# A change to a kernel

A Trainium2 kernel in raw Bass. Each change is traced through the code before it is run; then its result is given, and at the end why.

## The inputs

From the reference program:

~~~python
D_MODEL = 1024
BATCH = 1
SEQ = 128
DEPTH = 4
DEC_BATCH = 1
DEC_SEQ = 256
PAST_LEN = 128
GRID_W = 64
N_MIXERS = 3
N_LAYERS_DA = (DEPTH + 2) // 3
N_LAYERS_RWKV = (DEPTH + 1) // 3
N_LAYERS_SWA = DEPTH // 3
Q_BLOCK = 128
ROPE_BASE = 10000.0
NORM_EPS = 1e-6
D_FF = 4 * D_MODEL
NEG_INF = -1e30
DA_HEAD_DIM = 64
DA_HEADS = D_MODEL // (2 * DA_HEAD_DIM)
RWKV_HEAD = 64
RWKV_HEADS = D_MODEL // RWKV_HEAD
RWKV_DECAY_LORA = 64
RWKV_ICLR_LORA = 64
RWKV_GATE_LORA = 128
RWKV_GN_EPS = 64e-5
SWA_HEAD_DIM = 64
SWA_HEADS = D_MODEL // SWA_HEAD_DIM
SWA_KV_HEADS = SWA_HEADS // 4
SWA_GROUP = SWA_HEADS // SWA_KV_HEADS
WINDOW = 128
kernel_name = 'hybrid_diffusion_prefix_trunk_step'
f32 = jnp.float32
~~~

The reference program's inputs, by name, type and shape:

~~~text
x_prompt: float32 [1, 128, 1024]
x_sample: float32 [1, 256, 1024]
cache_da_k: float32 [1, 2, 128, 8, 128]
cache_da_v: float32 [1, 2, 128, 8, 128]
state_rwkv: float32 [1, 1, 2, 16, 64, 64]
cache_swa_k: float32 [1, 1, 128, 4, 64]
cache_swa_v: float32 [1, 1, 128, 4, 64]
c: float32 [1, 1024]
c_ctx: float32 [1024]
ada_w: float32 [4, 1024, 6144]
ada_b: float32 [4, 6144]
mlp_w1: float32 [4, 1024, 4096]
mlp_w2: float32 [4, 4096, 1024]
da_wqkv: float32 [2, 1024, 3072]
da_q_norm: float32 [2, 64]
da_k_norm: float32 [2, 64]
da_lambda: float32 [2, 4, 64]
da_subln: float32 [2, 128]
da_wo: float32 [2, 1024, 1024]
rwkv_mu: float32 [1, 6, 1024]
rwkv_wrkv: float32 [1, 3, 1024, 1024]
rwkv_w0: float32 [1, 2, 1024]
rwkv_w1: float32 [1, 2, 1024, 64]
rwkv_w2: float32 [1, 2, 64, 1024]
rwkv_a0: float32 [1, 2, 1024]
rwkv_a1: float32 [1, 2, 1024, 64]
rwkv_a2: float32 [1, 2, 64, 1024]
rwkv_g1: float32 [1, 1024, 128]
rwkv_g2: float32 [1, 128, 1024]
rwkv_k_k: float32 [1, 1024]
rwkv_k_a: float32 [1, 1024]
rwkv_r_k: float32 [1, 16, 64]
rwkv_ln_w: float32 [1, 1024]
rwkv_ln_b: float32 [1, 1024]
rwkv_wo: float32 [1, 1024, 1024]
swa_wqkv: float32 [1, 1024, 1536]
swa_q_norm: float32 [1, 64]
swa_k_norm: float32 [1, 64]
swa_sink: float32 [1, 16]
swa_wo: float32 [1, 1024, 1024]
~~~

## The kernel

This version passes the check below. Parts that the changes do not touch are left out, as marked.

~~~python
import math
from contextlib import ExitStack
import numpy as np
import concourse.bass as bass
from concourse import mybir
F32 = mybir.dt.float32
F32R = mybir.dt.float32r
ACT = mybir.ActivationFunctionType
ALU = mybir.AluOpType
AX_X = mybir.AxisListType.X
P = 128
D = 1024
KT = D // P
CTX, LAT, PAST = 128, 256, 128
TOK = CTX + LAT
# ... lines 16 to 26 left out
DECAY = math.exp(-0.5)
NEG_INF = -1e30
SCALE = HD ** -0.5
GROUPS = ((0, slice(0, CTX)), (1, slice(CTX, TOK)))
SLAB = 256
SLOTS = 4
ADA_SLOTS = 3
ADA_UNITS = 6 * D // SLAB
CONST_COLS = {}
# ... lines 36 to 89 left out
def build(nc, I, O):
    ctx = ExitStack()
    with ctx:
# ... lines 93 to 95 left out
        def sem(name):
            if name not in sems:
                sems[name] = ctx.enter_context(nc.semaphore(name))
            return sems[name]
        const = sb("const", CONST_N)
        K = {n: const[:, s] for n, s in CONST_COLS.items()}
# ... lines 102 to 108 left out
        slab = sb("slab", SLOTS, KT, SLAB)
# ... lines 110 to 119 left out
        def bank(b, *shape):
            n = int(np.prod(shape))
            v = psum[:, b, 0:n]
            return v if len(shape) == 1 else v.rearrange("p (a b) -> p a b", a=shape[0])
# ... lines 124 to 142 left out
        class Link:
# ... lines 144 to 150 left out
            def close(self):
                add(**{self.name: self.n})
# ... lines 153 to 169 left out
        def load_unit(sp, name, u):
# ... lines 171 to 174 left out
            sp.dma_start(slab[:, g % SLOTS], src(u)).then_inc(slab_ready[g % SLOTS], 16)
# ... lines 176 to 212 left out
        def ada_take(dve, layer, it):
# ... lines 214 to 216 left out
            dst = mod[:, layer, bass.ds(it * n, n), :].rearrange("p (s h) g -> p h s g", h=2)
# ... lines 218 to 227 left out
        def stat_act(act, k, squares):
            nc.scalar.activation(squares[:, k], xT[:, k], ACT.Square).then_inc(sem("sq_ready"), 1)
# ... lines 230 to 240 left out
        def norm_act(act, layer, half, out):
            norm_std(act, layer)
            act.wait_ge(sem("mod_ready"), 2 * (layer + 1))
            for k in range(KT):
                act.wait_ge(sem("xn_ready"), base("h_ready") + k + 1)
                for g, t in GROUPS:
                    ins = nc.scalar.activation(out(k, g), hT[:, k, t], ACT.Identity,
                                               scale=mod[:, layer, (3 * half + 1) * KT + k, g:g + 1],
                                               bias=mod[:, layer, 3 * half * KT + k, g:g + 1])
                ins.then_inc(sem("h_ready"), 1)
        def norm_dve(dve, link, layer=None, half=None):
# ... lines 252 to 281 left out
        def setup(following, room):
# ... lines 283 to 314 left out
            with nc.Block() as block:
# ... lines 316 to 325 left out
                def _(act):
                    for dst, s in loads:
                        act.dma_start(dst, s).then_inc(sem("rows_in"), 16)
                    for dst, s in x_loads:
                        act.dma_start(dst, s).then_inc(sem("x_in"), 16)
# ... lines 331 to 350 left out
                        nc.tensor.transpose(bank(i, n), rows[0:n, i], K["ident"][0:n, 0:n])\
# ... lines 352 to 423 left out
        def mlp(layer, following):
# ... lines 425 to 431 left out
            with nc.sbuf_tensor(f"parts{layer}", [P, 4 * KT * TOK + 6 * KT * SLAB + KT * CONDW], F32R) as parts, \
# ... lines 433 to 438 left out
                with nc.Block() as block:
                    @block.sync
                    def _(sp):
                        def quarter(i, last):
                            for r in range(UNITS):
                                if not (last and r >= SLOTS):
# ... lines 445 to 449 left out
                                    sp.dma_start(slab[:, slot], mlp_slab(layer, i + q, n)).then_inc(slab_ready[slot], 16)
# ... lines 451 to 476 left out
                                            pe.wait_ge(sem("hid_ready"), hb + k + 1 + i * KT)
# ... lines 478 to 502 left out
                    def _(act):
                        def hi(r, i):
# ... lines 505 to 507 left out
                            nc.scalar.activation(w[:, r % 2, 0], slab[:, g % SLOTS], ACT.Copy).then_inc(sem("hi_ready"), 1)
                        def hid_hi(n, i):
# ... lines 510 to 512 left out
                            nc.scalar.activation(hid[:, 0, n], hT[:, n], ACT.Square).then_inc(sem("hid_hi"), 1)
# ... lines 514 to 538 left out
                        for k in range(KT):
                            act.wait_ge(sem("h_ready"), base("h_ready") + k + 1)
                            nc.scalar.activation(h[:, 0, k], hT[:, k], ACT.Copy).then_inc(sem("h_hi"), 1)
# ... lines 542 to 555 left out
                                pool.wait_ge(sem("hid_sq"), hb + n + 1 + i * KT)
                                nc.gpsimd.tensor_tensor(hid[:, 1, n], square[:, n % 4], hid[:, 0, n].bitcast(F32), ALU.subtract)\
                                    .then_inc(sem("hid_ready"), 1)
# ... lines 559 to 569 left out
                                    dve.wait_ge(sem("hid_ready"), hb + n - 3 + i * KT)
                                nc.vector.tensor_tensor(square[:, n % 4], hT[:, n], hT[:, n], ALU.mult)\
                                    .then_inc(sem("hid_sq"), 1)
# ... lines 573 to 637 left out
        def qk_pe(pe, start, n_tiles, dst, ws):
            for n in range(n_tiles + 2):
# ... lines 640 to 656 left out
                if n >= 2:
# ... lines 658 to 660 left out
                    nc.tensor.matmul(bank(4 + m % 2, LAT), K["swap32"], dst(m)[:, CTX:TOK], start=True, stop=True)\
                        .then_inc(sem("partner"), 1)
        def qk_act(act, start, n_tiles, ws):
            runs, hb = run_after[start - 1] if start else 0, base("head_sq")
            for n in range(n_tiles + 1):
                if n < n_tiles:
                    act.wait_ge(run_done, runs + n + 1)
                    start_at(act, "head_norm", hb + n - 1)
                    nc.scalar.activation(ws["raw"][:, n % 2], bank(n % 2, TOK), ACT.Copy).then_inc(acc_taken, 1)
                    start_at(act, "head_sum", hb + n - 1)
                    act.wait_ge(acc_taken, base("acc_taken") + n + 1)
                    nc.scalar.activation(ws["sq"][:, n % 2], ws["raw"][:, n % 2], ACT.Square)\
                        .then_inc(sem("head_sq"), 1)
                if n >= 1:
# ... lines 675 to 677 left out
                    nc.scalar.activation(ws["rinv"][:, m % 2], bank(2 + m % 2, TOK), ACT.Sqrt, scale=1.0 / HD,
                                         bias=K["eps"]).then_inc(sem("head_std"), 1)
        def qk_dve(dve, link, n_tiles, dst, gain, ws):
            hb = base("head_sq")
            for n in range(n_tiles + 1):
                if n < n_tiles:
                    dve.wait_ge(sem("head_std"), hb + n + 1)
                    link(nc.vector.reciprocal(ws["rinv"][:, n % 2], ws["rinv"][:, n % 2]))
                    nc.vector.scalar_tensor_tensor(dst(n), ws["raw"][:, n % 2], gain(n), ws["rinv"][:, n % 2],
                                                   ALU.mult, ALU.mult).then_inc(sem("head_norm"), 1)
                if n >= 1:
                    m = n - 1
                    x = dst(m)[:, CTX:TOK]
                    dve.wait_ge(sem("partner"), hb + m + 1)
                    nc.vector.tensor_tensor(ws["turn"][:, m % 2], bank(4 + m % 2, LAT), K["sin"], ALU.mult)\
                        .then_inc(sem("partner_taken"), 1)
                    link(nc.vector.tensor_tensor(x, x, K["cos"], ALU.mult))
                    link(nc.vector.tensor_tensor(x, x, ws["turn"][:, m % 2], ALU.add))
        def v_pe(pe, start, units, g):
            for u in units:
                has_slab(pe, start + u)
                for t in range(TT):
                    start_at(pe, "acc_taken", base("acc_taken") + g - 1)
                    for k in range(KT):
                        mm = nc.tensor.matmul(bank(g % 2, SLAB), hT[:, k, t * P:(t + 1) * P],
                                              slab[:, (start + u) % SLOTS, k], start=k == 0, stop=k == KT - 1)
                    mm.then_inc(run_done, 1)
                    g += 1
        def v_act(act, start, units, g, v):
            runs = run_after[start - 1] if start else 0
            for i, u in enumerate(units):
                for t in range(TT):
                    act.wait_ge(run_done, runs + g + 1)
                    nc.scalar.activation(v[:, t, i * SLAB:(i + 1) * SLAB], bank(g % 2, SLAB), ACT.Copy)\
                        .then_inc(acc_taken, 1)
                    g += 1
        def turn_keys_pe(pe, kc, k, n, before):
# ... lines 715 to 717 left out
            for src, b0 in ((lambda c: kc[:, c * P:(c + 1) * P], 6), (lambda c: k[:, c, 0:CTX], 2)):
                for c in range(n):
                    mm = nc.tensor.transpose(bank(b0 + c // 4, 4, P)[:, c % 4], src(c), K["ident"])
                mm.then_inc(sem("keys_turned"), 1)
        cache_loads = [0]
        def turn_keys_act(act, k, kout, n):
            b = base("keys_turned")
            for i in range(2):
                act.wait_ge(sem("keys_turned"), b + i + 1)
                for q in range(0, n, 4):
                    m = min(4, n - q)
                    src = bank((6, 2)[i] + q // 4, m, P)
                    dst = k[:, q:q + m, TOK:TOK + PAST] if i == 0 else \
                        kout[:, q * P:(q + m) * P].rearrange("p (c t) -> p c t", c=m)
                    ins = nc.scalar.activation(dst, src, ACT.Copy)
# ... lines 733 to 737 left out
        def da(layer, following, room):
# ... lines 739 to 741 left out
            ws = {"raw": c(2, TOK), "sq": c(2, TOK), "rinv": c(2, TOK), "turn": c(2, LAT)}
# ... lines 743 to 749 left out
            def dst(n):
# ... lines 751 to 754 left out
            with nc.Block() as block:
# ... lines 756 to 763 left out
                def _(pe):
                    qk_pe(pe, start, n_tiles, dst, ws)
# ... lines 766 to 777 left out
                def _(dve):
                    link = Link(dve, "dve_step")
                    norm_dve(dve, link, layer, 0)
                    qk_dve(dve, link, n_tiles, dst, gain, ws)
                    link.close()
# ... lines 783 to 787 left out
            def keys(t):
                return (slice(0, CTX), (0,)) if t == 0 else (slice(CTX, TOK + PAST), (1, 2, 3))
            with nc.Block() as block:
                @block.tensor
                def _(pe):
                    for i in range(N + 2):
                        if i < N:
# ... lines 795 to 797 left out
                            for m in range(2):
                                r = slice(HD * m, HD * m + HD)
# ... lines 800 to 802 left out
                        if 1 <= i <= N:
# ... lines 804 to 807 left out
                            for b in range(len(vb)):
                                mm = nc.tensor.transpose(bank(4 + u % 2, TT, P)[:, b], pr[:, u % 2, b * P:(b + 1) * P],
                                                         K["ident"])
                            mm.then_inc(sem("pr_turned"), 1)
                        if i >= 2:
# ... lines 813 to 818 left out
                            for b, w in enumerate(vb):
# ... lines 820 to 824 left out
                def _(dve):
# ... lines 826 to 848 left out
                    link.close()
                @block.scalar
                def _(act):
                    for i in range(N + 2):
                        if i < N:
# ... lines 854 to 856 left out
                            for m in range(2):
                                nc.scalar.activation(probs[:, i % 2, m, 0:n], bank(2 * (i % 2) + m, n), ACT.Exp,
                                                     scale=SCALE, bias=neg[:, i % 2, 2 + m:3 + m],
                                                     accum_out=total[:, i % 2, m:m + 1]).then_inc(sem("exp_done"), 1)
                        if 1 <= i <= N:
# ... lines 862 to 865 left out
                            nc.scalar.activation(prT[:, u % 2, 0:n], bank(4 + u % 2, n), ACT.Copy)\
                                .then_inc(sem("prT_ready"), 1)
                        if i >= 2 and units[i - 2][1] == TT - 1:
                            h = units[i - 2][0]
                            act.wait_ge(sem("pv_done"), ub + i - 1)
                            nc.scalar.activation(o[:, h], bank(6 + h % 2, TOK), ACT.Copy).then_inc(sem("o_ready"), 1)
            add(unit=N, exp_done=2 * N)
            sb_ = base("o_sq")
            with nc.Block() as block:
# ... lines 875 to 878 left out
                def _(pe):
                    for h in range(KT):
                        pe.wait_ge(sem("o_sq"), sb_ + h + 1)
                        start_at(pe, "o_std", sb_ + h - 1)
                        nc.tensor.matmul(bank(2 + h % 2, TOK), K["ones"], hT[:, h], start=True, stop=True)\
# ... lines 884 to 886 left out
                def _(act):
                    for h in range(KT):
                        nc.scalar.activation(hT[:, h], o[:, h], ACT.Square).then_inc(sem("o_sq"), 1)
                    for h in range(KT):
                        act.wait_ge(sem("o_sum"), sb_ + h + 1)
                        start_at(act, "o_norm", sb_ + h - 1)
                        nc.scalar.activation(ws["rinv"][:, h % 2], bank(2 + h % 2, TOK), ACT.Sqrt, scale=1.0 / P,
                                             bias=K["eps"]).then_inc(sem("o_std"), 1)
                    wo_act(act, hT)
                @block.vector
                def _(dve):
# ... lines 898 to 903 left out
                    link.close()
# ... lines 905 to 911 left out
        def swa(layer, following, room):
# ... lines 913 to 915 left out
            ws = {"raw": c(2, TOK), "sq": c(2, TOK), "rinv": c(2, TOK), "turn": c(2, LAT)}
# ... lines 917 to 924 left out
            def dst(n):
# ... lines 926 to 929 left out
            with nc.Block() as block:
# ... lines 931 to 939 left out
                def _(pe):
                    qk_pe(pe, start, n_tiles, dst, ws)
# ... lines 942 to 945 left out
                    for i in range(2):
                        nc.tensor.matmul(bank(2 + i, TOK + PAST), K["swap64"], k[:, i], start=True, stop=True)\
                            .then_inc(sem("keys_swapped"), 1)
                @block.scalar
                def _(act):
# ... lines 951 to 958 left out
                    for i in range(2):
                        act.wait_ge(sem("keys_swapped"), i + 1)
                        nc.scalar.activation(k2[:, i], bank(2 + i, TOK + PAST), ACT.Copy)
                @block.vector
                def _(dve):
                    link = Link(dve, "dve_step")
                    norm_dve(dve, link, layer, 0)
                    qk_dve(dve, link, n_tiles, dst, gain, ws)
                    link.close()
# ... lines 968 to 974 left out
            def keys(t):
                return (slice(0, CTX), (0,)) if t == 0 else (slice(CTX, TOK + PAST), (1, 2, 3))
            with nc.Block() as block:
                @block.tensor
                def _(pe):
                    for i in range(N + 2):
                        if i < N:
# ... lines 982 to 985 left out
                            for m in range(2):
                                r = slice(HD * m, HD * m + HD)
# ... lines 988 to 991 left out
                        if 1 <= i <= N:
# ... lines 993 to 996 left out
                            for m in range(2):
                                for b in range(len(vb)):
                                    mm = nc.tensor.transpose(bank(4 + m, TT, P)[:, b],
                                                             probs[:, u % 2, m, b * P:(b + 1) * P], K["ident"])
                            mm.then_inc(sem("pr_turned"), 1)
                        if i >= 2:
# ... lines 1003 to 1009 left out
                            for m in range(2):
                                for b, w in enumerate(vb):
# ... lines 1012 to 1017 left out
                def _(dve):
# ... lines 1019 to 1049 left out
                    link.close()
                @block.scalar
                def _(act):
                    for i in range(N + 2):
                        if i < N:
# ... lines 1055 to 1058 left out
                            for m in range(2):
                                p = probs[:, i % 2, m, 0:n]
                                nc.scalar.activation(p, p, ACT.Exp, bias=x[:, 2 + m:3 + m],
                                                     accum_out=total[:, i % 2, m:m + 1]).then_inc(sem("exp_done"), 1)
                            nc.scalar.activation(total[:, i % 2, 2:4], x[:, 4:6], ACT.Exp).then_inc(sem("exp_done"), 1)
                        if 1 <= i <= N:
# ... lines 1065 to 1068 left out
                            nc.scalar.activation(prT[:, u % 2, :, 0:n], psum[:, 4:6, 0:n], ACT.Copy)\
                                .then_inc(sem("prT_ready"), 1)
                        if i >= 2 and units[i - 2][1] == TT - 1:
                            h = units[i - 2][0]
                            act.wait_ge(sem("pv_done"), ub + i - 1)
                            nc.scalar.activation(o[:, h], bank(6 + h % 2, TOK), ACT.Copy).then_inc(sem("o_ready"), 1)
# ... lines 1075 to 1091 left out
        V_MU, V_W0, V_A0, V_KK, V_KA, V_RK, V_LNW, V_LNB, V_1KA = 0, 6, 8, 10, 11, 12, 13, 14, 15
# ... lines 1093 to 1096 left out
        def step_loads(sp, j, stage_in):
# ... lines 1098 to 1100 left out
            else:
                sp.wait_ge(sem("lora"), j * 5)
            for i, w in enumerate((I["rwkv_w2"][0].rearrange("z r d -> (z r) d"),
                                   I["rwkv_a2"][0].rearrange("z r d -> (z r) d"), I["rwkv_g2"][0])):
                sp.dma_start(slab[:, 3, i, 0:P], w[:, bass.ds(j * P, P)]).then_inc(sem("l_in"), 16)
            if j:
                sp.wait_ge(sem("v_proj"), j)
            for m in (1, 0, 2):
                sp.dma_start(slab[:, m, :, 0:P],
# ... lines 1110 to 1113 left out
            for z in range(2):
                for hh in range(2):
                    r = slice(64 * hh, 64 * hh + 64)
# ... lines 1117 to 1120 left out
        def rwkv(layer, following, room):
            c = Carve(room)
            xs = c(3, KT, TOK)
            mids = c(3, TOK)
            stage_in, stage_out, S = c(2, P), c(2, P), c(2, 2, P)
# ... lines 1126 to 1129 left out
            with nc.Block() as block:
                @block.gpsimd
                def _(pool):
# ... lines 1133 to 1136 left out
                    nc.gpsimd.memset(S, 0.0)
                @block.scalar
                def _(act):
                    for i, w in enumerate((I["rwkv_w1"][0], I["rwkv_a1"][0])):
# ... lines 1141 to 1147 left out
                    for i, f in enumerate((ACT.Tanh, ACT.Copy, ACT.Sigmoid)):
                        ins = nc.scalar.activation(mids[:, i], bank(2 + i, TOK), f)
                    ins.then_inc(sem("tile_done"), 1)
                @block.vector
                def _(dve):
# ... lines 1153 to 1155 left out
                    for k in range(KT):
# ... lines 1157 to 1170 left out
                        for m in (3, 4, 5, 0, 1, 2):
                            dst = xs[:, m, k] if m < 3 else mixed[:, k % 2, m - 3]
                            for g, t in GROUPS:
                                n = t.stop - t.start
                                ins = nc.vector.scalar_tensor_tensor(
                                    dst[:, t], d[:, t], vecs[:, (V_MU + m) * KT + k:(V_MU + m) * KT + k + 1],
# ... lines 1177 to 1179 left out
                    link.close()
# ... lines 1181 to 1188 left out
                        mm.then_inc(sem("mix_used" if k < KT - 1 else "mids_done"), 1)
                @block.sync
                def _(sp):
                    step_loads(sp, 0, stage_in)
            norm_counts()
# ... lines 1194 to 1200 stand in the diff
            pp, pi = c(2, NCH, CH + 1), c(2, TOK)
            AR, bT, kTil = c(2, NCH, 2, CH), c(2, TOK), c(2, TOK)
            LB, MC = spare(2, 6, 2 * CH), spare(2, 6, 2 * CH)
            LM, T = spare(2, 6, P), c(2, 6, P)
            TTr = [slab[:, z, 0:6, P:2 * P] for z in range(2)]
            X = [slab[:, 2 + z, 0:6, P:2 * P] for z in range(2)]
# ... lines 1207 to 1221 left out
            PER = dict(raw=6, tile_done=1, lora=5, k_proj=1, r_proj=1, v_proj=1, k_in=1, rec_in=1, v_in=1, pj=1, kk_sum=1, kk_sq=1, kk_std=1, kk_max=1, v_turned=1, s0_turned=2,
# ... lines 1223 to 1225 left out
                       r_done=8, r_in=8, u_done=8, u_in=8, s_done=8, s_new=6, y_in=1, y_sum=1, mean=1, yc=1, yc_sq=1,
                       var=1, gn_std=1, bonus_in=1, bonus_sum=1, fin_turned=1, fin_ready=1, zero=1, bb=2,
                       state_in=64, state_out=64, w_in=48, l_in=48, dstep=0, pstep=0)
            class Step:
                def __init__(self, eng, j):
                    self.eng, self.j, self.made = eng, j, {}
                def wait(self, name, k, back=0):
                    v = self.j * PER[name] + (k + START.get(name, 0) - back * PER[name])
                    self.eng.wait_ge(sem(name), v)
                def inc(self, name, ins):
                    self.made[name] = self.made.get(name, 0) + 1
                    ins.then_inc(sem(name), 1)
                def link(self, name, ins):
                    self.inc(name, ins)
                    self.wait(name, self.made[name])
                def close(self):
                    for n, m in self.made.items():
                        assert m == PER[n], (n, m, PER[n])
            START = {"tile_done": 1}
            PER["dstep"], PER["pstep"] = DSTEPS, PSTEPS
# ... lines 1246 to 1248 left out
            def half(z, s):
                cp = s % 2 if z == 0 else 1 - s % 2
                return slice(CH * cp, CH * cp + CH)
            idx = [(hh, tt) for hh in range(2) for tt in range(TT)]
            with nc.Block() as block:
# ... lines 1254 to 1260 left out
                def _(pe):
                    def projections(j):
                        pe.wait_ge(sem("w_in"), 48 * (j + 1))
                        for name, m, b in (("k_proj", 1, 1), ("r_proj", 0, 5)):
                            for k in range(KT):
                                mm = nc.tensor.matmul(bank(b, TOK), slab[:, m, k, 0:P], xs[:, m, k],
# ... lines 1267 to 1271 left out
                        for t in range(TT):
                            for k in range(KT):
                                mm = nc.tensor.matmul(bank(1, TT, P)[:, t], xs[:, 2, k, t * P:(t + 1) * P],
                                                      slab[:, 2, k, 0:P], start=k == 0, stop=k == KT - 1)
                                if t == TT - 1 and k == KT - 1:
# ... lines 1277 to 1298 stand in the diff
                            st.inc("s0_turned", nc.tensor.transpose(bank((2, 6)[z], P), stage_in[:, z], K["ident"]))
                        st.wait("kk_sq", 1)
                        st.wait("v_in", 1)
                        st.inc("kk_sum", nc.tensor.matmul(bank(1, TOK), K["blocks"], sq, start=True, stop=True))
                        for t in range(TT):
                            mm = nc.tensor.transpose(bank(0, TT, P)[:, t], vtok[:, t], K["ident"])
                        st.inc("v_turned", mm)
                        for z in range(2):
                            st.wait("raw", 6)
# ... lines 1308 to 1313 left out
                            for half_, (name, src, b) in enumerate((("prod1", bT, 0), ("prod2", kTil, 2))):
                                if half_:
                                    st.wait("kt_ready", z + 1)
                                for hh in range(2):
                                    r = slice(64 * hh, 64 * hh + 64)
                                    for ch in range(NCH):
                                        q = slice(CH * (ch % 2), CH * (ch % 2) + CH)
# ... lines 1321 to 1326 left out
                        for z in range(2):
                            st.wait("lb_ready", z + 1)
                            for hh in range(2):
                                r = slice(64 * hh, 64 * hh + 64)
                                for ch in range(NCH):
                                    q = slice(CH * (ch % 2), CH * (ch % 2) + CH)
# ... lines 1333 to 1336 left out
                        for z in range(2):
                            st.wait("mc_ready", z + 1)
                            for i, src in enumerate((bT, kTil)):
                                for t in range(TT):
                                    mm = nc.tensor.transpose(bank(4 * z + 2 + i, TT, P)[:, t],
                                                             src[:, z, t * P:(t + 1) * P], K["ident"])
# ... lines 1343 to 1369 left out
                        for s in range(4):
                            for z in range(2):
                                q = half(z, s)
                                st.wait("x_ready", 9 + z)
                                if s:
                                    st.wait("s_new", S_NEW[(z, s - 1)])
                                    st.wait("r_in", 2 * (s - 1) + z + 1)
                                for stream, ch in chunks(z, s):
                                    at = stream * P
                                    nc.tensor.matmul(psum[q, 4 * z, at:at + P], AR[:, z, ch, 0], S[:, z, stream],
# ... lines 1380 to 1401 left out
                            for z in range(2):
                                q = half(z, s)
                                st.wait("u_in", 2 * s + z + 1)
                                for stream, ch in chunks(z, s):
                                    t, at = ch // 2, ch * CH
                                    nc.tensor.matmul(psum[:, 4 * z + 3, at:at + CH], S[:, z, stream], AR[:, z, ch, 1],
                                                     start=True, stop=False)
                                    for hh in range(2):
                                        r = slice(64 * hh, 64 * hh + 64)
# ... lines 1411 to 1417 left out
                                    if s < 3:
                                        a2 = stream * P
                                        nc.tensor.matmul(psum[:, 4 * z + 2, a2:a2 + P], tok[q, z, 0, t],
                                                         U[q, z, a2:a2 + P], start=True, stop=False)
                                        mm = nc.tensor.matmul(psum[:, 4 * z + 2, a2:a2 + P], tok[q, z, 1, t],
# ... lines 1423 to 1441 stand in the diff
                    def take(j, name, done, dst, b):
                        act.wait_ge(sem(done), j + 1)
                        nc.scalar.activation(dst, bank(b, TOK), ACT.Copy).then_inc(sem(name), 1)
                    def take_values(j):
                        take(j, "v_in", "v_proj", vtoks[:, j % 2].rearrange("p t c -> p (t c)"), 1)
# ... lines 1447 to 1465 stand in the diff
                                                                  scale=-DECAY))
                            st.inc("powers", nc.scalar.activation(pi[:, z], cum[:, z], ACT.Exp, scale=DECAY))
                        st.wait("kk_max", 1)
                        st.inc("kk_std", nc.scalar.activation(inv, inv, ACT.Sqrt))
# ... lines 1470 to 1475 stand in the diff
                            st.wait("tok_turned", z + 1)
                            st.inc("tok_ready", nc.scalar.activation(
                                tok[:, z].rearrange("p a t c -> p a (t c)"), psum[:, 4 * z + 2:4 * z + 4, 0:TOK], ACT.Copy))
                        for n in range(1, LEVELS):
                            for z in range(2):
# ... lines 1481 to 1484 left out
                                st.inc("x_ready", nc.scalar.activation(six(X[z]), banks(4 * z), ACT.Copy))
                        for s in range(4):
                            for z in range(2):
# ... lines 1488 to 1492 left out
                                st.inc("r_in", nc.scalar.activation(R[q, z, 0:n], psum[q, 4 * z, 0:n], ACT.Copy))
                            for z in range(2):
# ... lines 1495 to 1499 left out
                                st.inc("u_in", nc.scalar.activation(U[q, z, 0:n], psum[q, 4 * z, 2 * P:2 * P + n], ACT.Copy))
                            if j < KT - 1 and s == 1:
                                take(j + 1, "k_in", "k_proj", kT, 1)
                            if j < KT - 1 and s == 2:
                                st.wait("bonus_in", 1)
# ... lines 1505 to 1538 stand in the diff
                            st.wait("bb", z + 1)
                            st.inc("kd_ready", nc.gpsimd.tensor_tensor(kd[:, z], kT, kd[:, z], ALU.mult))
                        st.wait("rec_in", 1)
                        for z in range(2):
                            st.wait("powers", 2 * z + 1)
                            st.inc("r_ready", nc.gpsimd.tensor_tensor(AR[:, z, :, 1], own(rT), pp[:, z, :, 1 - z:CH + 1 - z],
# ... lines 1545 to 1548 left out
                        for z in range(2):
# ... lines 1550 to 1552 left out
                            st.inc("tt_ready", nc.gpsimd.tensor_tensor(TTr[z], TTr[z], over(K["ident"], 6), ALU.add))
# ... lines 1554 to 1556 left out
                                st.wait("x_done", 2 * (n - 2) + z + 1)
                                level(n, z)
                        st.link("pstep", nc.gpsimd.tensor_tensor(bonus, kd[:, 0], kd[:, 1], ALU.add))
                        st.link("pstep", nc.gpsimd.tensor_tensor(bonus, bonus, rT, ALU.mult))
                        st.inc("bonus_in", nc.gpsimd.tensor_scalar(bonus, bonus, par[:, V_RK:V_RK + 1], None, ALU.mult))
# ... lines 1562 to 1577 stand in the diff
                                                                 par[:, V_1KA:V_1KA + 1], ALU.mult, ALU.add))
                        st.wait("kk_sum", 1)
                        st.inc("kk_max", nc.vector.tensor_scalar(inv, bank(1, TOK), 1e-24, None, ALU.max))
                        st.wait("kk_std", 1)
                        link(nc.vector.reciprocal(inv, inv))
                        st.wait("k_in", 1)
                        link(nc.vector.scalar_tensor_tensor(kn, kT, par[:, V_KK:V_KK + 1], inv, ALU.mult, ALU.mult))
                        for z in range(2):
                            link(nc.vector.tensor_tensor(rate[:, z], rate[:, z], kn, ALU.mult))
                            st.wait("powers", 2 * z + 2)
                            st.inc("bt_ready", nc.vector.tensor_tensor(bT[:, z], rate[:, z], pi[:, z], ALU.mult))
# ... lines 1589 to 1593 left out
                        for z in range(2):
                            for name, dst, b, prod in (("lb_ready", LB, 0, "prod1"), ("mc_ready", MC, 2, "prod2")):
# ... lines 1596 to 1598 left out
                                st.inc(name, nc.vector.tensor_tensor(
                                    dst[:, z].rearrange("p (h t) c -> p h t c", h=2), src, m, ALU.mult))
                        for z in range(2):
# ... lines 1602 to 1607 left out
                            st.inc("t_ready", nc.vector.tensor_tensor(T[:, z], T[:, z], over(K["ident"], 6), ALU.add))
# ... lines 1609 to 1620 left out
                        for s in range(3):
                            for z in range(2):
# ... lines 1623 to 1625 left out
                                for stream, ch in cs:
                                    pc = pp[:, z, ch, end:end + 1]
                                    ins = nc.vector.scalar_tensor_tensor(fresh[:, z, stream], psum[:, 4 * z + 2, stream * P:(stream + 1) * P],
                                                                         pc, K["blocks"], ALU.mult, ALU.mult)
                                link(ins)
                                for stream, ch in cs:
                                    pc = pp[:, z, ch, end:end + 1]
                                    ins = nc.vector.scalar_tensor_tensor(S[:, z, stream], S[:, z, stream], pc, fresh[:, z, stream],
                                                                         ALU.mult, ALU.add)
                                st.inc("s_new", ins)
                        st.wait("s_done", 8)
                        st.wait("y_sum", 1)
                        st.inc("y_in", nc.vector.tensor_tensor(yT, bank(7, TOK), yT, ALU.add))
                        st.wait("mean", 1)
                        st.inc("yc", nc.vector.scalar_tensor_tensor(tmp, bank(0, TOK), -1.0 / HD, yT, ALU.mult, ALU.add))
                        st.wait("bonus_sum", 1)
# ... lines 1642 to 1647 stand in the diff
                        link(nc.vector.tensor_scalar(tmp, tmp, par[:, V_LNW:V_LNW + 1], par[:, V_LNB:V_LNB + 1],
                                                     ALU.mult, ALU.add))
                        link(nc.vector.tensor_tensor(tmp, tmp, yT, ALU.add))
# ... lines 1651 to 1656 stand in the diff
                def _(sp):
                    load_phase(sp, f"wo{layer}", following)
                @block.tensor
                def _(pe):
                    wo_pe(pe, f"wo{layer}", hT, lambda k: None, xs[:, 0])
# ... lines 1662 to 1669 left out
        def finish(room):
            carve = Carve(room)
            ytok = carve(TT, D)
            with nc.Block() as block:
                @block.tensor
                def _(pe):
                    for t in range(TT):
                        for q in range(2):
# ... lines 1678 to 1680 left out
                            for k in range(4):
                                mm = nc.tensor.transpose(bank(n % 2, 4, P)[:, k], xT[:, 4 * q + k, t * P:(t + 1) * P],
                                                         K["ident"])
# ... lines 1684 to 1691 left out
                def _(sp):
                    for t in range(TT):
                        sp.wait_ge(sem("y_taken"), 2 * (t + 1))
                        dst = O["y_prompt"][0] if t == 0 else O["y_sample"][0, (t - 1) * P:t * P]
                        sp.dma_start(dst, ytok[:, t]).then_inc(sem("out"), 16)
# ... lines 1697 to 1720 left out
def kernel(**inputs):
# ... lines 1722 to 1726 left out
    I = {n[3:]: nc.dram_tensor(n, a.shape, mybir.dt.from_np(a.dtype), kind="ExternalInput").ap()
         for n, a in arrays.items()}
    O = {n: nc.dram_tensor(f"out_{n}", s, F32, kind="ExternalOutput").ap() for n, s in OUTPUTS.items()}
# ... lines 1730 to 1732 left out
~~~

## The check

Each version is built for the chip and then run in the instruction-level simulator with its race detector on. The run must end, and the outputs must be finite and agree with the reference within bounds. A version can fail by a data race, a semaphore race, a deadlock, NaN or inf, wrong values, a read of memory that it has not written, or a refusal by the build. The simulator fills memory that was never written with NaN and refuses most reads of bytes that still belong to an earlier tile.

## Change 1, to the kernel above

~~~diff
--- before.py
+++ after.py
@@ -1194,7 +1194,7 @@
             c.at = shared
             spare = Carve(ada_slab[:, :, :, :].rearrange("p s k n -> p (s k n)"))
             rT, kT, vtoks, vT, gT, kn, bonus = c(TOK), c(TOK), c(2, TT, P), c(TOK), c(TOK), c(TOK), c(TOK)
-            par = c(16)
+            pars = c(2, 16)
             sq, inv, yT, tmp = c(TOK), c(TOK), c(TOK), c(TOK)
             decay, rate, kd = c(2, TOK), c(2, TOK), c(2, TOK)
             cum = c(2, TOK)
@@ -1277,22 +1277,25 @@
                                     mm.then_inc(sem("v_proj"), 1)
                                 if k % 3 == 2 or k == KT - 1:
                                     yield
+                    def lora(st, kinds):
+                        for i in kinds:
+                            kind, z, b = ((0, 0, 2), (0, 1, 5), (1, 0, 3), (1, 1, 6), (2, 0, 7))[i]
+                            r = slice(0, P) if kind == 2 else slice(64 * z, 64 * z + 64)
+                            st.inc("lora", nc.tensor.matmul(bank(b, TOK), slab[r, 3, kind, 0:P], mids[r, kind],
+                                                            start=True, stop=True))
                     for piece in projections(0):
                         pass
+                    st = Step(pe, 0)
+                    st.wait("tile_done", 0)
+                    st.wait("rec_in", 1)
+                    st.wait("l_in", 48)
+                    lora(st, range(5))
                     for j in range(KT):
-                        st = Step(pe, j)
                         vtok = vtoks[:, j % 2]
                         ahead = projections(j + 1) if j < KT - 1 else iter(())
                         def pieces(n):
                             for _ in range(n):
                                 next(ahead, None)
-                        st.wait("tile_done", 0)
-                        st.wait("rec_in", 1)
-                        st.wait("l_in", 48)
-                        for i, (kind, z, b) in enumerate(((0, 0, 2), (0, 1, 5), (1, 0, 3), (1, 1, 6), (2, 0, 7))):
-                            r = slice(0, P) if kind == 2 else slice(64 * z, 64 * z + 64)
-                            st.inc("lora", nc.tensor.matmul(bank(b, TOK), slab[r, 3, kind, 0:P], mids[r, kind],
-                                                            start=True, stop=True))
                         st.wait("state_in", 64)
                         for z in range(2):
                             st.wait("raw", 4)
@@ -1423,19 +1426,27 @@
                                                               vtok[q, t], start=False, stop=True)
                                 st.inc("s_done", mm)
                             pieces(3 if s == 3 else 2)
+                        nxt = Step(pe, j + 1) if j < KT - 1 else None
+                        st.wait("s_new", 6)
+                        for z in range(2):
+                            mm = nc.tensor.transpose(bank(6, 2, P)[:, z], S[:, z, 1], K["ident"])
+                        st.inc("fin_turned", mm)
                         st.wait("y_in", 1)
                         st.inc("mean", nc.tensor.matmul(bank(0, TOK), K["blocks"], yT, start=True, stop=True))
                         st.wait("bonus_in", 1)
                         st.inc("bonus_sum", nc.tensor.matmul(bank(4, TOK), K["blocks"], bonus, start=True, stop=True))
-                        st.wait("s_new", 6)
-                        for z in range(2):
-                            mm = nc.tensor.transpose(bank(2, 2, P)[:, z], S[:, z, 1], K["ident"])
-                        st.inc("fin_turned", mm)
+                        if nxt:
+                            nxt.wait("rec_in", 1)
+                            nxt.wait("l_in", 48)
+                            lora(nxt, (0, 1))
+                            nxt.wait("v_in", 1)
                         st.wait("yc_sq", 1)
-                        if j < KT - 1:
-                            pe.wait_ge(sem("v_in"), j + 2)
                         st.inc("var", nc.tensor.matmul(bank(1, TOK), K["blocks"], sq, start=True, stop=True))
+                        if nxt:
+                            st.wait("fin_ready", 1)
+                            lora(nxt, (2, 3, 4))
                         st.close()
+                        st = nxt
                 @block.scalar
                 def _(act):
                     act.wait_ge(sem("ends_one"), 1)
@@ -1447,19 +1458,22 @@
                     take(0, "k_in", "k_proj", kT, 1)
                     take(0, "rec_in", "r_proj", rT, 5)
                     take_values(0)
-                    for j in range(KT):
-                        st = Step(act, j)
-                        st.wait("tile_done", 0)
-                        st.wait("pj", 1)
-                        for i, (dst, v, b) in enumerate(((decay, V_W0, 2), (decay, V_W0, 5), (rate, V_A0, 3), (rate, V_A0, 6))):
+                    def gates(st, which):
+                        for i in which:
+                            dst, v, b = ((decay, V_W0, 2), (decay, V_W0, 5), (rate, V_A0, 3), (rate, V_A0, 6))[i]
                             z = i % 2
                             st.wait("lora", i + 1)
                             st.inc("raw", nc.scalar.activation(dst[:, z], bank(b, TOK), ACT.Sigmoid,
-                                                               bias=par[:, v + z:v + z + 1]))
+                                                               bias=pars[:, st.j % 2, v + z:v + z + 1]))
+                    def key_squares(st):
                         st.wait("k_in", 1)
-                        st.inc("kk_sq", nc.scalar.activation(sq, kT, ACT.Square, scale=par[:, V_KK:V_KK + 1]))
-                        st.wait("lora", 5)
-                        st.inc("raw", nc.scalar.activation(gT, bank(7, TOK), ACT.Copy))
+                        st.inc("kk_sq", nc.scalar.activation(sq, kT, ACT.Square,
+                                                             scale=pars[:, st.j % 2, V_KK:V_KK + 1]))
+                    st = Step(act, 0)
+                    st.wait("pj", 1)
+                    gates(st, range(4))
+                    key_squares(st)
+                    for j in range(KT):
                         for z in range(2):
                             st.wait("scan", z + 1)
                             st.inc("powers", nc.scalar.activation(pp[:, z, :, 1 - z:CH + 1 - z], own(cum[:, z]), ACT.Exp,
@@ -1470,6 +1484,9 @@
                         for z in range(2):
                             st.wait("s0_turned", z + 1)
                             st.inc("s0_ready", nc.scalar.activation(S[:, z, 0], bank((2, 6)[z], P), ACT.Copy))
+                        st.wait("lora", 5)
+                        st.wait("tile_done", 0)
+                        st.inc("raw", nc.scalar.activation(gT, bank(7, TOK), ACT.Copy))
                         st.wait("v_turned", 1)
                         st.inc("raw", nc.scalar.activation(vT, bank(0, TOK), ACT.Copy))
                         for z in range(2):
@@ -1505,34 +1522,47 @@
                                 take(j + 1, "rec_in", "r_proj", rT, 5)
                         st.wait("s_done", 8)
                         st.inc("y_sum", nc.scalar.activation(yT, bank(3, TOK), ACT.Copy))
-                        if j < KT - 1:
+                        st.wait("fin_turned", 1)
+                        if j:
+                            act.wait_ge(sem("state_out"), j * 64)
+                        st.inc("fin_ready", nc.scalar.activation(stage_out.rearrange("p z c -> p (z c)"), bank(6, 2 * P),
+                                                                 ACT.Copy))
+                        nxt = Step(act, j + 1) if j < KT - 1 else None
+                        if nxt:
                             take_values(j + 1)
                         st.wait("yc", 1)
                         st.inc("yc_sq", nc.scalar.activation(sq, tmp, ACT.Square))
-                        st.wait("fin_turned", 1)
-                        st.inc("fin_ready", nc.scalar.activation(stage_out.rearrange("p z c -> p (z c)"), bank(2, 2 * P),
-                                                                 ACT.Copy))
+                        if nxt:
+                            nxt.wait("pj", 1)
+                            gates(nxt, (0, 1))
                         st.wait("var", 1)
                         st.inc("gn_std", nc.scalar.activation(inv, bank(1, TOK), ACT.Sqrt, scale=1.0 / HD,
                                                               bias=K["gn_eps"]))
-                        st.close()
+                        if nxt:
+                            gates(nxt, (2, 3))
+                            key_squares(nxt)
                         act.wait_ge(sem("fin_ready"), j + 1)
                         for z in range(2):
                             for hh in range(2):
                                 r = slice(64 * hh, 64 * hh + 64)
                                 act.dma_start(flat3(O["new_state_rwkv"][0, 0, z, bass.ds(j * 2 + hh, 1)]),
                                               stage_out[r, z, r]).then_inc(sem("state_out"), 16)
-                        act.wait_ge(sem("state_out"), j * 64 + 64)
+                        st.close()
+                        st = nxt
+                    act.wait_ge(sem("state_out"), KT * 64)
                 @block.gpsimd
                 def _(pool):
                     nc.gpsimd.memset(pp, 1.0).then_inc(sem("ends_one"), 1)
                     vec3 = vecs[:, :].rearrange("p (v k) -> p v k", k=KT)
                     for j in range(KT):
                         st = Step(pool, j)
-                        st.wait("tile_done", 0)
+                        par = pars[:, j % 2]
+                        st.wait("tile_done", 0, back=min(j, 1))
                         st.link("pstep", nc.gpsimd.tensor_copy(par[:, 0:15], vec3[:, :, bass.ds(j, 1)].rearrange("p v k -> p (v k)")))
                         st.inc("pj", nc.gpsimd.tensor_scalar(par[:, V_1KA:V_1KA + 1], par[:, V_KA:V_KA + 1], -1.0, 1.0,
                                                              ALU.mult, ALU.add))
+                        if j:
+                            st.wait("fin_turned", 1, back=1)
                         st.inc("zero", nc.gpsimd.memset(S[:, :, 1], 0.0))
                         st.wait("k_in", 1)
                         for z in range(2):
@@ -1562,16 +1592,19 @@
                         st.close()
                 @block.vector
                 def _(dve):
-                    for j in range(KT):
-                        st = Step(dve, j)
-                        def link(ins):
-                            st.link("dstep", ins)
-                        st.wait("pj", 1)
+                    def scans(st):
                         for z in range(2):
                             st.wait("raw", z + 1)
                             rev = slice(None) if z == 0 else slice(None, None, -1)
                             st.inc("scan", nc.vector.tensor_tensor_scan(cum[:, z, rev], K["restart"], decay[:, z, rev], 0.0,
                                                                         ALU.mult, ALU.add))
+                    st = Step(dve, 0)
+                    scans(st)
+                    for j in range(KT):
+                        par = pars[:, j % 2]
+                        def link(ins):
+                            st.link("dstep", ins)
+                        st.wait("pj", 1)
                         for z in range(2):
                             st.wait("raw", 3 + z)
                             st.inc("bb", nc.vector.tensor_scalar(kd[:, z], rate[:, z], par[:, V_KA:V_KA + 1],
@@ -1642,6 +1675,9 @@
                         st.wait("raw", 6)
                         st.wait("yc", 1)
                         link(nc.vector.tensor_tensor(yT, bank(4, TOK), vT, ALU.mult))
+                        nxt = Step(dve, j + 1) if j < KT - 1 else None
+                        if nxt:
+                            scans(nxt)
                         st.wait("gn_std", 1)
                         link(nc.vector.reciprocal(inv, inv))
                         link(nc.vector.tensor_tensor(tmp, tmp, inv, ALU.mult))
@@ -1651,6 +1687,7 @@
                         st.wait("fin_ready", 1)
                         st.inc("tile_done", nc.vector.tensor_tensor(flat(hT[:, bass.ds(j, 1), :]), tmp, gT, ALU.mult))
                         st.close()
+                        st = nxt
             stored["state_out"] = 64 * KT
             with nc.Block() as block:
                 @block.sync
~~~

### Trace

1. Hunks in order.
- `par = c(16)` becomes `pars = c(2, 16)`: 64 more bytes per partition.
- PE: the five lora matmuls (banks 2, 5, 3, 6, 7) become `lora(st, kinds)`. Step 0's run before the loop; the in-loop waits on `tile_done`, `rec_in` and `l_in` go.
- PE tail: `fin_turned` moves to bank 6 and ahead of `mean`; `lora(nxt, (0, 1))` goes before `var`, `lora(nxt, (2, 3, 4))` after `fin_ready`.
- Act head: `gates` and `key_squares`; step 0's are hoisted. The `gT` copy moves after `s0_ready`, with the `tile_done` wait.
- Act tail: `fin_ready` from bank 6 before `take_values`; next gates and square; `state_out` is awaited one step late.
- Pool: slot `pars[:, j % 2]`, `tile_done` relaxed by one step, a `fin_turned` wait before the `zero` memset.
- DVE: `scans(nxt)` placed after the `yT` multiply.

2. Do the counters still fit? `wait` asks for `j*PER + k + START - back*PER`. `raw` has PER 6: four gates, then `gT`, `vT`. For j=0 the gates give 1..4 and the copies 5, 6; gates of step 1 give 7..10, all on Act in program order. `scans(nxt)` at j=0 asks 7 and 8, which are step 1's gates 0 and 1. `lora`: step 0 makes 1..5, tail 0 makes 6, 7 and then 8, 9, 10. `close` sees lora 5, raw 6, kk_sq 1, scan 2 because counts sit in each Step's `made`. At j=7 `nxt` is None and nothing is added. The `link` closure reads `st` when called, and `scans` has its own parameter, so `dstep` stays on step j.

3. Is bank 6 free for `fin_turned`? It holds `psum[:, 4*z+2]` for z=1, read by DVE's `fresh`. PE runs `st.wait("s_new", 6)` first: three s times two z, all reads done. The output is 256 columns, inside a bank, and Act reads `bank(6, 2 * P)` after `fin_turned`. That closes it.

4. Lora banks in the tail. Bank 2: last reader is again DVE before `s_new` 6, already awaited. Bank 5: r_proj of j+1, evacuated by `rec_in`, awaited by `nxt.wait("rec_in", 1)` = j+2. Bank 3: read by Act's `y_sum`; PE waited `y_in`, which DVE raises after waiting `y_sum`. Bank 7: read by DVE's `y_in` itself. Bank 6: read by `fin_ready`, awaited just before `lora(nxt, (2, 3, 4))`. Meanwhile DVE reads bank 4 and Act reads banks 1, 2, 5: no bank shared with a PE write in flight. The Trainium skill's PSUM page makes any two engines in one bank and quadrant a collision, so disjoint banks or a wait are needed, and each pair has one.

5. Next step's PE without `tile_done`. `s0_turned` writes banks 2 and 6 after `raw` 4, which includes gate 0 (bank 2) and gate 3 (bank 6). `kk_sum` writes bank 1 after `kk_sq`; Act issued that after `gn_std`, the reader of bank 1, and the ScalarE queue is strict FIFO, with `raw` 4 of the next step also behind `gn_std`. `v_turned` writes bank 0, whose reader `yc` preceded `yc_sq`, awaited by PE. The prods wait `raw` 6, covering `gT` in bank 7 and `vT` in bank 0. Bank 4, read by the `yT` multiply, is next written for z=1's prod1; DVE's `bt_ready` of j+1 is later in its stream than that multiply, and the scans that feed it too. The exact wait stands at lines 1308 to 1313, left out; independently, `raw` 6 of j+1 follows Act's `tile_done` wait, which follows the multiply. Settled.

6. `sq` and `inv`. `key_squares(nxt)` overwrites `sq`, read by the `var` matmul; Act has waited `var`. `kk_max` writes `inv` on DVE after the `reciprocal` and multiply of step j, both `link` calls whose `dstep` increments DVE has itself awaited; `kk_std` waits `kk_max`.

7. `decay`, `rate`, `cum`. Gates 0, 1 of j+1 overwrite `decay`; its reader is the scan of j, which Act awaited with `scan` z+1 before `powers`. Gates 2, 3 overwrite `rate`; DVE's last printed use is `bt_ready`, and the chain through prods to `y_in` and `yc` reaches Act's `yc` wait. `scans(nxt)` overwrites `cum`, read by Act's `powers`; DVE waited `powers` 2 and 4 for `bT`. `powers` of j+1 rewrite `pp`, read by DVE in the state update, earlier than `scans(nxt)` in its stream; pool's `r_ready` use fed the chunk loop. Whether left-out lines alias these buffers is not visible.

8. `gT` and `vT`. `tile_done` of step j reads `gT`, the `yT` multiply reads `vT`. In step j+1 Act waits `tile_done` at (j+1)+0+1 = j+2, meaning the initial one plus steps 0..j. Both copies follow that wait.

9. Pool slots. Step 0: back 0, waits 1. Step 1: 1+1-1 = 1, slot 1 never used. Step 2: waits 2, so step 0 is finished and slot 0 free. Step 7 waits 7, steps 0..5 finished, slot 1 last used by 5. Act's reads of a slot are its gates and `kk_sq`, upstream of that `tile_done`. Readers wait `pj`: `nxt.wait("pj", 1)` on Act, `st.wait("pj", 1)` on DVE.

10. The `zero` memset of `S[:, :, 1]` formerly sat behind `tile_done`. Step j now waits `fin_turned` = j, i.e. step j-1's transposes. PE's earlier reads of S are before them in order, and DVE's writes end at `s_new` 6, which PE awaited. Later pool work: `kd` is rewritten only after `bb` of the new step; `bonus` comes after that, and its old reader `bonus_sum` precedes DVE's tail.

11. `stage_out`. At j=1 Act waits `state_out` 64, four transfers of 16; at j=7, 448. Only one step's DMAs are outstanding at each wait, so an exact total is meant. Issue waits `fin_ready` j+1. The end waits 512.

12. Can the tail deadlock? PE: `fin_turned` needs only `s_new`. `y_in` needs Act's `y_sum`, issued before Act's `fin_turned` wait. `lora(nxt, (0, 1))` needs `rec_in` (taken at s=2) and `l_in`. The SP loads for j+1 wait `lora` = 5(j+1), complete by tail j-1, and precede in `step_loads` the weights that projections(j+1) already need during step j. `nxt.wait("v_in", 1)` needs `take_values`, behind `fin_ready`. Act's `pj` of j+1 needs `tile_done` of j-1 only. Act's gates need lora 1, 2, already issued. DVE's `scans(nxt)` needs those gates, which need `yc`, issued earlier by DVE; `var` needs `yc_sq`; gates 2, 3 need PE's `fin_ready`, given by Act earlier. No cycle.

13. Slab reuse: lora of j+1 reads `slab[:, 3, kind, 0:P]`, while `X[1]` lies in columns P:2P. The next load over those bytes waits 5(j+2) loras. `mids` is unchanged after the first block, and step 0 waits `tile_done` 1.

14. Weighing. No fault follows from the printed lines. The riskiest access is the early lora write to banks 2 and 5, closed by `s_new` 6 and `nxt.wait("rec_in", 1)`; next is the early `zero`, closed by the `fin_turned` wait with `back=1`. What remains is aliasing or a use of `par` in left-out lines. The forecast is that the check passes.

Verdict before the run: it passes the check (chance of passing: 82 in 100).

### Result

The version passed the check.

## Why change 1 passed

A near version failed with a data race:

~~~text
RaceCondition: Single-core race (core 0)
WRITE(parts1) without proper synchronization with prior op READ(room_1) that updates state_out to 464, but this WRITE only waited on state_out >= 448. The prior op is SDMA packets on HWDGE queue of Activation (qActDynamicHW) engines 0,1,2,3,4,5,6,7,8,9,10,11,12,13,14,15 (#65 on engine 0).
Prior Instruction I-10300 : ACT DMACopy wait:S[fin_ready]>=8 out=[dt.float32@out_new_state_rwkv_set+57344:[[64, 64], [1, 64]]] in=[dt.float32@room_1_set+10624:[[27004, 64], [1, 64]]] queue=qActDynamicHW mode=Copy oob_is_err=True cce_op=AluOpType.bypass single_packet=False ant_dge_precooked=False  update:S[state_out]+=16
[cut]
~~~

From that version to this one:

~~~diff
--- before.py
+++ after.py
@@ -1550,4 +1550,5 @@
                         st.close()
                         st = nxt
+                    act.wait_ge(sem("state_out"), KT * 64)
                 @block.gpsimd
                 def _(pool):
~~~

The easiest place to break was the relaxed store wait. The earlier kernel ended each step with `act.wait_ge(sem("state_out"), j * 64 + 64)`. Change 1 instead waits `j * 64`, before `fin_ready` rewrites `stage_out`. At j=7 that is 448, so the four stores of step 7 are still unwaited when the loop ends. `act.wait_ge(sem("state_out"), KT * 64)` waits 512 and closes them before Act leaves the block.

The near version differs by that line alone. Its message names the pair: `WRITE(parts1)` waited only on `state_out >= 448`, while the prior `READ(room_1)` raises the count to 464. The read is I-10300, waiting `S[fin_ready]>=8`, hence j=7, and 464 = 448 + 16 makes it that step's first store. Its source is `stage_out[r, z, r]`, carved from `room`; `parts1` is the later `mlp` tensor.

The rule comes from the DMA page of the Trainium skill: only the full completion increment shows a transfer is finished. The message shows it applied to a source whose bytes are written again. In the passing version the other hand-offs are kept by waits such as `st.wait("s_new", 6)`, `nxt.wait("rec_in", 1)`, `nxt.wait("v_in", 1)` and the later `tile_done` wait on Act.

On a chip. No chip run of this version is shown, and a pass in the simulator leaves that open.

The trace in hindsight. The forecast was right. Step 11 decided it: "The end waits 512" is the line the near version lacked. The step did not say which later write it protects, and step 14 ranked other accesses as riskiest.

Step 12 is false in "needs `tile_done` of j-1 only". Pool reaches step j+1 only after its step j work, with waits on `k_in`, `bb`, `rec_in`, `powers` and `x_done`. It is harmless: Act waits `bonus_in`, Pool's last instruction of step j, at s == 2, before the tail.

Steps 7 and 14 left doubts on unprinted lines (aliasing, a use of `par`); the pass settles them for the simulator.

To carry over. When a per-step wait for a DMA's completion is moved one step late, check that the last step's transfers are awaited in full before later code writes the buffer they read, including a differently named tensor over the same bytes.
